# A change to a kernel

A Trainium2 kernel in Tile. Each change is traced through the code before it is run; then its result is given, and at the end why.

## The inputs

From the reference program:

~~~python
D_MODEL = 1024
BATCH = 1
SEQ = 1024
DEPTH = 1
D_SSM = 384
SSM_GROUP = 16
N_SSM_GROUPS = D_SSM // SSM_GROUP
SSM_STATE = 64
POOL_WINDOWS = (2, 4, 8, 16)
N_POOL_GROUPS = len(POOL_WINDOWS)
POOL_GROUP = 64
D_POOL = N_POOL_GROUPS * POOL_GROUP
MAX_WINDOW = max(POOL_WINDOWS)
SGU_HEADS = 6
SGU_HEAD_DIM = 64
D_SGU = SGU_HEADS * SGU_HEAD_DIM
CHUNK = 128
D_MIX = D_SSM + D_POOL + D_SGU
D_IN = D_SSM + D_POOL + 2 * D_SGU
D_FF = ((8 * D_MODEL // 3 + 255) // 256) * 256
EPS = 1e-6
kernel_name = "hybrid_s5_pool_sgu_trunk"
_first_inputs = setup_inputs
_narrow_inputs = setup_inputs
~~~

The reference program's inputs, by name, type and shape:

~~~text
x: float32 [1, 1024, 1024]
g_mix: float32 [1, 1024]
w_in: float32 [1, 1024, 1408]
A_re: float32 [1, 24, 64]
A_im: float32 [1, 24, 64]
log_dt: float32 [1, 24]
B_re: float32 [1, 24, 64, 16]
B_im: float32 [1, 24, 64, 16]
C_re: float32 [1, 24, 16, 64]
C_im: float32 [1, 24, 16, 64]
D_skip: float32 [1, 384]
w_glu: float32 [1, 384, 384]
b_glu: float32 [1, 384]
w_pool: float32 [1, 4, 64, 64]
pool_scale: float32 [1, 256]
sgu_ln_g: float32 [1, 384]
sgu_ln_b: float32 [1, 384]
w_spatial: float32 [1, 6, 128, 128]
b_spatial: float32 [1, 6, 128]
w_out: float32 [1, 1024, 1024]
g_ffn: float32 [1, 1024]
w_gate: float32 [1, 1024, 2816]
w_up: float32 [1, 1024, 2816]
w_down: float32 [1, 2816, 1024]
g_final: float32 [1024]
~~~

## The kernel

This version passes the check below. Parts that the changes do not touch are left out, as marked.

~~~python
import math
from contextlib import ExitStack
import numpy as np
import concourse.bass as bass
import concourse.tile as tile
from concourse import mybir
from concourse._compat import with_exitstack
F32 = mybir.dt.float32
F32R = mybir.dt.float32r
I32 = mybir.dt.int32
AF = mybir.ActivationFunctionType
ALU = mybir.AluOpType
PSUM = bass.MemoryType.PSUM
P = 128
D = 1024
NT = 1024
KD = D // P
DFF = 2816
NF = DFF // P
D_SSM = 384
G = 24
CH = 16
NS = 64
L = 8
EPS = 1e-6
WINDOWS = (2, 4, 8, 16)
NCW, NCR, NCC, NDO, NDR = (int(v) for v in '0,1,6,9,24'.split(","))
N4, N5, NSB, NWO = (int(v) for v in '11,9,4,6'.split(","))
SEQ = '0v1woBu2uuup'
SEQ2 = 'aVYqYYAGb'
KA = [int(c) for c in '567']
KB = [k for k in (3, 4, 0, 1, 2, 5, 6, 7) if k not in KA]
ENG = dict(e.split(":") for e in 'sq:0,wq:001,tc:101,ts:010,m1:101,m2:001,ps:01010,vl:100,ln:0,wl:0,wo:0,vq:000,vv:111,vs:000,t1:0000,t2:0110,T2:0010,T3:0010,T4:0000,gs:1111,fl:0001,cq:0,pw:1,gz:0001,rs:0000,dg:0,am:00,fg:1001,fa:0011'.split(","))
NVT = 2
NWARM = 11
NTAIL = 4
@with_exitstack
def trunk(ctx: ExitStack, tc: tile.TileContext, A, O):
    nc = tc.nc
    V, S, GP, PE, SY = nc.vector, nc.scalar, nc.gpsimd, nc.tensor, nc.sync
    mult, add, sub = ALU.mult, ALU.add, ALU.subtract
    def en(key, i=0, default="0"):
        v = ENG.get(key, default)
        return GP if v[i % len(v)] == "1" else V
    def behind(first, *later):
        for i in later:
            tc.add_manual_dep(i.ins, first.ins.name, mybir.DependencyInfo(mybir.DependencyClass.NoSync, mybir.DependencyReason.DATA), reason="order")
    const = ctx.enter_context(tc.tile_pool(name="const", bufs=1))
    dram = ctx.enter_context(tc.tile_pool(name="dram", bufs=1, space=bass.MemoryType.DRAM))
    sc4, scK, scR = ExitStack(), ExitStack(), ExitStack()
    kst = scK.enter_context(tc.tile_pool(name="kst", bufs=1, side="right"))
    bigp = sc4.enter_context(tc.tile_pool(name="bigp", bufs=1))
    s4 = sc4.enter_context(tc.tile_pool(name="s4", bufs=N4))
    s5 = sc4.enter_context(tc.tile_pool(name="s5", bufs=N5))
    x1d = dram.tile([P, 8, 2, 512], F32, name="x1d")
    actd = dram.tile([NF // 2, 7, P, 512], F32, name="actd")
    td = dram.tile([NF // 2, 4, P, 512], F32, name="td")
    def slot(shape, dt, name):
        return s4.tile(shape, dt, tag="s4", name=name)
    def slot5(shape, dt, name):
        return s5.tile(shape, dt, tag="s5", name=name)
    ident = const.tile([P, P], F32, tag="ident", name="ident")
    ones = const.tile([P, P], F32, tag="ones", name="ones")
    pcol = const.tile([P, 32], F32, tag="pcol", name="pcol")
    ssm = kst.tile([P, 3, G], F32, tag="ssm", name="ssm")
    S.dma_start(pcol, A["pcol"])
    GP.memset(ones, 1.0)
    warm = const.tile([P, 1], F32, tag="warm", name="warm")
# ... lines 69 to 71 left out
    def rsqrt(dst, src, shape, pool, eng):
        bits = pool.tile(shape, I32, tag="rs_i", name="rs_i", bufs=2)
        t = pool.tile(shape, F32, tag="rs_t", name="rs_t", bufs=2)
        vh = pool.tile(shape, F32, tag="rs_v", name="rs_v", bufs=2)
        V.tensor_scalar(bits, src.bitcast(I32), -0.5, float(0x5F3759DF), mult, add)
        eng.tensor_scalar(vh, src, -0.5, None, mult)
        y = bits.bitcast(F32)
        for it in range(3):
            eng.tensor_tensor(t, y, y, mult)
            eng.tensor_tensor(t, t, vh, mult)
            o = dst if it == 2 else y
            eng.scalar_tensor_tensor(o, t, 1.5, y, add, mult)
    def inv_rms(dst, ss, pool, rest=None, e=V):
        bits = pool.tile([P, 1], I32, tag="ir_i", name="ir_i", bufs=3)
        t = pool.tile([P, 1], F32, tag="ir_t", name="ir_t", bufs=3)
        vh = pool.tile([P, 1], F32, tag="ir_v", name="ir_v", bufs=3)
# ... lines 88 to 97 left out
    def sm(name, dt=F32):
        return kst.tile([P, G], dt, tag="sm_" + name, name="sm_" + name)
# ... lines 100 to 117 left out
    def sincos(sn, cs, th, e):
        k, r, z, h, m, n, t, u = (sm(x) for x in ("sk", "sr", "sz", "sh", "smm", "snn", "st", "su"))
        RND = 12582912.0
# ... lines 121 to 152 left out
    pw = kst.tile([P, 2, 9, G], F32, tag="pw", name="pw")
    pw_r, pw_i = pw[:, 0], pw[:, 1]
    pw_is = kst.tile([P, 8, G], F32, tag="pw_is", name="pw_is")
    mag8 = sm("mag8")
    f_re, f_ims = sm("fre"), sm("fims")
    ecs = kst.tile([P, 8, 2, G], F32, tag="ecs", name="ecs")
    ec, es = ecs[:, :, 0], ecs[:, :, 1]
    def ssm_params():
# ... lines 161 to 188 left out
        t4, u4 = (kst.tile([P, 2, 4, G], F32, tag="pt_" + x, name="pt_" + x) for x in "tu")
# ... lines 190 to 206 left out
    def csquare(e, z, o):
        sq, d = (kst.tile([P, 2, G], F32, tag="q_" + x, name="q_" + x) for x in "sd")
# ... lines 209 to 220 left out
    def state_in(i):
# ... lines 222 to 224 left out
        def bb(t):
            return t[:, gs].unsqueeze(2).to_broadcast([P, G8, L, CH])
        def bw(t):
            return t[:, 0:8, gs].rearrange("p t g -> p g t").unsqueeze(3).to_broadcast([P, G8, L, CH])
# ... lines 229 to 231 left out
        for q in range(2):
            pw = py(f"wtr{i}{q}")
            for g in range(4):
                PE.transpose(pw[:, g * P:(g + 1) * P], wp[:, q * 4 + g].rearrange("p s c -> p (s c)"), ident)
            S.copy(w[:, q * 4:q * 4 + 4], pw.rearrange("p (g m) -> p g m", g=4))
        return w
# ... lines 238 to 258 left out
    xhl = [bigp.tile([P, 2, KD // 2, NT], F32R, tag=f"big{i}", name=f"xhl{i}") for i in range(2)]
    def xs(hl, k, c):
        return xhl[k // 4][:, hl, k % 4, c]
    psA = ExitStack()
    ps = psA.enter_context(tc.tile_pool(name="ps", bufs=1, space=PSUM))
    def pm(name, shape=(P, 512)):
        return ps.tile(list(shape), F32, tag="pm", name=name, bufs=4)
    def py(name, shape=(P, 512)):
        return ps.tile(list(shape), F32, tag="py", name=name, bufs=2)
    def px(name, shape=(P, 512)):
        return ps.tile(list(shape), F32, tag="px", name=name, bufs=2)
    scA = ExitStack()
    scV, scO = ExitStack(), ExitStack()
    pv = scV.enter_context(tc.tile_pool(name="pv", bufs=1))
    pa = scA.enter_context(tc.tile_pool(name="pa", bufs=1, side="right"))
    def mm3(out, lh, ll, rh, rl, start, stop, more=False):
        PE.matmul(out, lh, rh, start=start, stop=False, skip_group_check=more)
        PE.matmul(out, lh, rl, start=False, stop=False, skip_group_check=more)
        return PE.matmul(out, ll, rh, start=False, stop=stop, skip_group_check=more)
    def load_w(k, c0, n, e, eh=S):
        raw = pa.tile([P, 384], F32, tag="wraw", name=f"wraw{c0}_{k}", bufs=3)
        SY.dma_start(raw[:, :n], A["w_in"][k * P:(k + 1) * P, c0:c0 + n])
        w = pa.tile([P, 2, 384], F32R, tag="w3", name=f"w{c0}_{k}", bufs=8)
        (S.copy if eh is S else eh.tensor_copy)(w[:, 0, :n], raw[:, :n])
        e.tensor_tensor(w[:, 1, :n], raw[:, :n], w[:, 0, :n], sub)
        return w
    wm = py("warm")
    for i in range(NWARM):
        PE.matmul(wm[:, 0:P], ones, ones, start=True, stop=True)
    zap = [(pm if i < 4 else px)(f"za{i}") for i in range(6)]
    sqs = slot([P, NT], F32, "sqs")
    par = slot5([P, 2, G, CH], F32, "parB")
    btmp = slot5([P, 2, G, CH], F32, "btmp")
    for k in range(KD):
# ... lines 293 to 297 left out
        if k == 0:
            S.dma_start(ssm, A["ssm"])
            S.dma_start(ident, A["ident"])
            S.dma_start(par, A["sB"][:, 0:2])
        for c in halves:
# ... lines 303 to 311 left out
        for m in range(3):
            for h in range(2):
                ms, hs = slice(m * P, (m + 1) * P), slice(h * 512, (h + 1) * 512)
                mm3(zap[m * 2 + h], w[:, 0, ms], w[:, 1, ms], xs(0, k, hs), xs(1, k, hs), k == 0, k == KD - 1)
    zdram = dram.tile([D_SSM, 8, P], F32, name="zdram")
    zf = [slot([P, 8, P], F32, f"zf{m}") for m in range(3)]
    def zhalf(m, h):
        return zf[m].rearrange("p s j -> p j s")[:, h * 64:(h + 1) * 64]
    with tc.high_priority():
        for i in range(6):
            S.copy(zhalf(i // 2, i % 2), zap[i].rearrange("p (j s) -> p j s", s=8))
        pq = py("ssq", (P, 8))
        for n in range(8):
            PE.matmul(pq[:, n:n + 1], sqs[:, n * P:(n + 1) * P], ones[:, 0:1], start=True, stop=True)
        rstd = kst.tile([P, 8], F32, tag="rstd", name="rstd")
        msq = kst.tile([P, 8], F32, tag="msq", name="msq")
        V.tensor_scalar(msq, pq, 1.0 / D, EPS, mult, add)
        rsqrt(rstd, msq, [P, 8], const, V)
        dg = slot([P, 8, P], F32, "dg")
        V.tensor_tensor(dg, ident.unsqueeze(1).to_broadcast([P, 8, P]), rstd.unsqueeze(2).to_broadcast([P, 8, P]), mult)
        rsb = slot([P, NT], F32, "rsb")
        spread = []
        for hb in range(2):
            pr = py(f"rsb{hb}")
            for n in range(4):
                spread.append(PE.matmul(pr[:, n * P:(n + 1) * P], ones, dg[:, hb * 4 + n], start=True, stop=True))
            S.copy(rsb[:, hb * 512:(hb + 1) * 512], pr)
        for m in range(3):
# ... lines 340 to 345 left out
    bq = kst.tile([P, 2, G, CH], F32, tag="bq", name="bq")
    def bcc(a):
        return a.unsqueeze(2).to_broadcast([P, G, CH])
# ... lines 349 to 355 left out
    def load_u(i, slot5=slot5):
        u = slot5([P, G8, P], F32, f"u{i}")
        for s in range(8):
            src = zdram[i * P:(i + 1) * P, s].rearrange("(g c) j -> c g j", c=CH)
            (SY if s % 2 else S).dma_start(u[(7 - s) * CH:(8 - s) * CH], src)
        return u
    wsr = slot([P, 6, P], F32, "wsr")
    msk = pa.tile([P, P], F32, tag="msk", name="msk")
# ... lines 364 to 369 left out
    def swap(dst, src):
        SY.dma_start(dst[0:64], src[64:128])
        S.dma_start(dst[64:128], src[0:64])
    def scan_block(i):
# ... lines 374 to 379 left out
        for q in range(2):
            pxx = py(f"x{i}{q}")
            for g in range(4):
                gl = q * 4 + g
                PE.matmul(pxx[:, g * P:(g + 1) * P], w[:, gl], u[:, gl], start=True, stop=True)
            S.copy(h[:, q * 4:q * 4 + 4, 1:], pxx.rearrange("p (g m) -> p g m", g=4)[:, :, 0:P - 1])
        swap(hs, h)
# ... lines 387 to 398 left out
    def yt(k, h):
        if (k, h) not in yT:
            yT[k, h] = slot([P, 2, 512], F32R, f"yT{k}_{h}")
        return yT[k, h]
    def z_b():
        wb = [load_w(k, 384, 256, en('wl', k, '1')) for k in range(KD)]
        for m in range(2):
            ub.append(slot([P, NT], F32, f"ub{m}"))
            for h in range(2):
                pz = pm(f"zb{m}{h}")
                for k in range(KD):
                    ms, hs = slice(m * P, (m + 1) * P), slice(h * 512, (h + 1) * 512)
                    mm3(pz, wb[k][:, 0, ms], wb[k][:, 1, ms], xs(0, k, hs), xs(1, k, hs), k == 0, k == KD - 1)
                V.tensor_tensor(ub[m][:, hs], pz, rsb[:, hs], mult)
    wpr = pa.tile([P, 2, P], F32, tag="wpr", name="wpr")
    wph = kst.tile([P, 2, 2, P], F32R, tag="wph", name="wph")
    pinv = kst.tile([P, 2, 16], F32, tag="pinv", name="pinv")
# ... lines 416 to 419 left out
    def shifted_sum(e, dst, src, d, p0):
        e.tensor_tensor(dst[p0:, d:], src[p0:, d:], src[p0:, 0:NT - d], add)
        V.tensor_copy(dst[p0:, 0:d], src[p0:, 0:d])
    def pool_mix(m):
# ... lines 424 to 434 left out
        for h in range(2):
# ... lines 436 to 438 left out
            GP.tensor_tensor(phl[:, 1], w2[:, hs], phl[:, 0], sub)
            pz = px(f"pl{m}{h}")
            mm3(pz, wph[:, 0, m], wph[:, 1, m], phl[:, 0], phl[:, 1], True, True)
            y = yt(3 + m, h)
            S.mul(y[:, 0], pz, pscale[:, m:m + 1])
            V.scalar_tensor_tensor(y[:, 1], pz, pscale[:, m:m + 1], y[:, 0], mult, sub)
    lngb = pv.tile([P, 2, 384], F32, tag="lngb", name="lngb")
    S.dma_start(lngb, A["lngb"])
    st6 = kst.tile([P, 8, 6], F32, tag="st6", name="st6")
    mv = kst.tile([P, 8, 2], F32, tag="mv", name="mv")
    lrs = kst.tile([P, 8], F32, tag="lrs", name="lrs")
    wv, wu, mx = [], [], []
    def z_v(b):
# ... lines 452 to 454 left out
        vt = pv.tile([P, 4, 384], F32, tag="vt", name=f"vt{b}", bufs=NVT)
        for n in range(4 * b, 4 * b + 4):
            pz = pm(f"zv{n}")
            c = slice(n * P, (n + 1) * P)
            for k in range(KD):
                last = mm3(pz[:, 0:384], xs(0, k, c), xs(1, k, c), wv[k][:, 0], wv[k][:, 1], k == 0, k == KD - 1)
            if n == 0:
                behind(last, *spread)
            v = vt[:, n % 4]
            S.activation(v, pz[:, 0:384], AF.Gelu_apprx_tanh, scale=rstd[:, n:n + 1])
# ... lines 465 to 479 left out
        for h in range(6):
            pz = px(f"sp{h}{b}")
            c = slice((h % 2) * 64, (h % 2) * 64 + 64)
            mm3(pz[:, 0:256], wsh[:, h], wsl[:, h], vhl[h // 2][:, 0, :, c], vhl[h // 2][:, 1, :, c], True, True)
            S.activation(mx[h // 2][:, bs, c], pz[:, 0:256].rearrange("p (n d) -> p n d", n=4), AF.Identity, bias=bsp[:, h:h + 1])
    def z_u(n):
        if not wu:
            wu.extend(load_w(k, 640, 384, en('wl', k, '1')) for k in range(KD))
        pz = pm(f"zu{n}")
        c = slice(n * P, (n + 1) * P)
        for k in range(KD):
            mm3(pz[:, 0:384], xs(0, k, c), xs(1, k, c), wu[k][:, 0], wu[k][:, 1], k == 0, k == KD - 1)
        gu = pa.tile([P, 384], F32, tag="gu", name=f"gu{n}", bufs=2)
        S.activation(gu, pz[:, 0:384], AF.Gelu_apprx_tanh, scale=rstd[:, n:n + 1])
        pt = px(f"yc{n}", (P, 384))
        for i in range(3):
            V.tensor_tensor(gu[:, i * P:(i + 1) * P], gu[:, i * P:(i + 1) * P], mx[i][:, n], mult)
            PE.transpose(pt[:, i * P:(i + 1) * P], gu[:, i * P:(i + 1) * P], ident)
        h, c = n // 4, slice((n % 4) * P, (n % 4) * P + P)
        for i in range(3):
            y = yt(5 + i, h)
            S.copy(y[:, 0, c], pt[:, i * P:(i + 1) * P])
            V.tensor_tensor(y[:, 1, c], pt[:, i * P:(i + 1) * P], y[:, 0, c], sub)
    nwo = nwt = 0
    def wo_tile(name):
        nonlocal nwt
        nwt += 1
        return (po if (nwt - 1) % 6 < 3 else pb).tile([P, 2, 512], F32R, tag="wo", name=name, bufs=3)
    def load_wo(k, h):
        nonlocal nwo
        nwo += 1
        if nwo <= 3:
            raw = slot5([P, 2, 512], F32, f"oraw{k}_{h}")[:, 0]
        else:
            raw = pb.tile([P, 512], F32, tag="oraw", name=f"oraw{k}_{h}", bufs=2)
        SY.dma_start(raw, A["w_out"][k * P:(k + 1) * P, h * 512:(h + 1) * 512])
        w = wo_tile(f"wo{k}_{h}")
        S.copy(w[:, 0], raw)
        en('wo', k).tensor_tensor(w[:, 1], raw, w[:, 0], sub)
        return w
    un = 0
    for st in SEQ:
# ... lines 522 to 525 left out
        elif st in "vw":
            z_v("vw".index(st))
            if st == "w":
                scV.close()
                po = scO.enter_context(tc.tile_pool(name="po", bufs=1, reuse_waits="tile"))
# ... lines 531 to 540 left out
    pb = scB.enter_context(tc.tile_pool(name="pb", bufs=1, reuse_waits="tile"))
    sb = scB.enter_context(tc.tile_pool(name="sb", bufs=NSB, reuse_waits="tile"))
    def slotb(shape, dt, name):
        return sb.tile(shape, dt, tag="sb", name=name)
    x1 = {}
    def x1v(n, h):
        return x1[n][:, h]
    def out_tile(ks, w, h, n, first):
        pz = pm(f"wo{h}{n}{int(first)}")
        c = slice((n % 4) * P, (n % 4) * P + P)
        for q, k in enumerate(ks):
            y = yt(k, n // 4)
            mm3(pz, y[:, 0, c], y[:, 1, c], w[k][:, 0], w[k][:, 1], q == 0, q == len(ks) - 1)
        V.tensor_tensor(x1v(n, h), pz, x1v(n, h), add)
    def out_part_a(ks, h):
        w = {k: load_wo(k, h) for k in ks} if h else wa0
        for n in range(8):
            if h == 0:
                x1[n] = slot5([P, 2, 512], F32, f"x1_{n}")
                SY.dma_start(x1[n], A["xtok"][:, n].rearrange("p (h d) -> p h d", h=2))
            out_tile(ks, w, h, n, True)
    def out_part_b(ks, after):
        for h in range(2):
            w = {k: load_wo(k, h) for k in ks}
            for n in range(8):
                out_tile(ks, w, h, n, False)
                after(n, h)
    parc = slotb([P, 2, G, CH], F32, "parC")
    dsk = slotb([CH, G, CH], F32, "dsk")
    S.dma_start(parc, A["sB"][:, 2:4])
    S.dma_start(dsk, A["dskip"])
    bigS = bigp.tile([P, 8192], F32, tag="big0", name="bigS")
    vv = bigS[:, 0:3456].rearrange("p (g t c) -> p g t c", g=G, t=9)
    tt = bigS[:, 3456:6528].rearrange("p (g m) -> p g m", g=G)
    vq = bigS[:, 6528:6528 + 1152].rearrange("p (g t c) -> p g t c", g=G8, t=9)
    kall = bigS[0:CH, 6528:6528 + 1536].rearrange("p (g m) -> p g m", g=G // 2)
    def s5_weights():
        GP.tensor_scalar(parc[:, 0], parc[:, 0], sgn, -1.0, mult, mult)
        for i in range(3):
            gs = slice(i * G8, (i + 1) * G8)
            def bc(t):
                return t[:, gs].unsqueeze(2).to_broadcast([P, G8, 9, CH])
            def bw(t):
                return t[:, :, gs].rearrange("p t g -> p g t").unsqueeze(3).to_broadcast([P, G8, 9, CH])
            en('vv', i, '1').tensor_tensor(vv[:, gs], bc(parc[:, 0]), bw(pw_r), mult)
            en('vq', i).tensor_tensor(vq, bc(parc[:, 1]), bw(pw_i), mult)
            en('vs', i).tensor_tensor(vv[:, gs], vv[:, gs], vq, sub)
        GP.memset(tt, 0.0)
        GP.tensor_tensor(dsk, dsk, ident[0:CH, 0:CH].unsqueeze(1).to_broadcast([CH, G, CH]), mult)
        for hf in range(2):
            for q in range(3):
                pk = py(f"k{hf}{q}")
                for g in range(4):
                    gg = hf * 12 + q * 4 + g
                    PE.matmul(pk[0:CH, g * P:(g + 1) * P], bq[:, 0, gg], vv[:, gg, 0:8].rearrange("p t c -> p (t c)"), start=True, stop=True)
                S.copy(kall[:, q * 4:q * 4 + 4], pk[0:CH].rearrange("p (g m) -> p g m", g=4))
            GP.tensor_tensor(kall[:, :, 0:CH], kall[:, :, 0:CH], dsk[:, hf * 12:hf * 12 + 12], add)
            for s in range(8):
                (SY if s % 2 else S).dma_start(tt[(7 - s) * CH:(8 - s) * CH, hf * 12:hf * 12 + 12, s * CH:], kall[:, :, 0:P - s * CH])
    gT = bigp.tile([P, 3, 2, NT], F32R, tag="big1", name="gT")
    def s5_out(i):
        u = load_u(i, slotb)
        yg = slotb([P, 8, P], F32, f"yg{i}")
        for q in range(2):
            pyy = py(f"y{i}{q}")
            for g in range(4):
                g8 = q * 4 + g
                gg = i * G8 + g8
                o = pyy[:, g * P:(g + 1) * P]
                PE.matmul(o, u[:, g8], tt[:, gg], start=True, stop=False)
                PE.matmul(o, hs_[i][:, g8], vv[:, gg, 1:9].rearrange("p t c -> p (t c)"), start=False, stop=True)
            ov = yg.rearrange("p s (g c) -> p g s c", c=CH)[:, q * 4:q * 4 + 4]
            S.activation(ov, pyy.rearrange("p (g s c) -> p g s c", g=4, s=8), AF.Gelu_apprx_tanh)
        for q in range(2):
            pt = px(f"gt{i}{q}")
            for s in range(4):
                PE.transpose(pt[:, s * P:(s + 1) * P], yg[:, q * 4 + s], ident)
            pv = pt.rearrange("p (s j) -> p s j", s=4)
            hv = gT[:, i, 0].rearrange("p (j s) -> p s j", s=8)[:, q * 4:q * 4 + 4]
            lv = gT[:, i, 1].rearrange("p (j s) -> p s j", s=8)[:, q * 4:q * 4 + 4]
            S.copy(hv, pv)
            V.tensor_tensor(lv, pv, hv, sub)
    def glu():
        wg = []
        for k in range(3):
            raw = pb.tile([P, 512], F32, tag="oraw", name=f"graw{k}", bufs=2)
            SY.dma_start(raw[:, 0:384], A["w_glu"][k * P:(k + 1) * P])
            w = wo_tile(f"wg{k}")
            S.copy(w[:, 0, 0:384], raw[:, 0:384])
            V.tensor_tensor(w[:, 1, 0:384], raw[:, 0:384], w[:, 0, 0:384], sub)
            wg.append(w)
        for h in range(2):
            hs = slice(h * 512, (h + 1) * 512)
            for m in range(3):
                pz = px(f"glu{h}{m}")
                ms = slice(m * P, (m + 1) * P)
                for k in range(3):
                    mm3(pz, wg[k][:, 0, ms], wg[k][:, 1, ms], gT[:, k, 0, hs], gT[:, k, 1, hs], k == 0, k == 2)
                t = slotb([P, 2, 512], F32, f"glt{h}{m}")
                S.activation(t[:, 0], pz, AF.Sigmoid, bias=b_glu[:, m:m + 1])
                GP.tensor_tensor(t[:, 1], gT[:, m, 0, hs], gT[:, m, 1, hs], add)
                V.tensor_tensor(t[:, 0], t[:, 0], t[:, 1], mult)
                y = yt(m, h)
                S.copy(y[:, 0], t[:, 0])
                V.tensor_tensor(y[:, 1], t[:, 0], y[:, 0], sub)
    wd = A["w_down"].rearrange("(p q r) c -> p q r c", q=2, r=P)
    a, b = slice(0, 512), slice(512, 1024)
    class Rights:
        def __init__(o, k):
            o.p, h = divmod(k, 2)
            o.c, o.n = slice(h * 256, h * 256 + 256), f"{o.p}{h}"
        def load(o, e, first):
            o.r = [tr.tile([P, 2, 256], F32, tag=f"t{q}", name=f"t{q}_{o.n}") for q in range(2)]
            o.x = tr.tile([P, 256], F32, tag="x", name=f"tx_{o.n}")
            for q, r in enumerate(o.r):
                i = e.dma_start(r, wd[o.p, q].rearrange("r (q c) -> r q c", q=2)[:, :, o.c])
                if first is not None:
                    behind(first, i)
        def sums(o, first):
            r0, r1 = o.r
            behind(first, V.tensor_tensor(o.x, r0[:, 1], r1[:, 1], add))
            behind(first, V.tensor_tensor(r0[:, 1], r0[:, 1], r0[:, 0], add))
            V.tensor_tensor(r1[:, 1], r1[:, 1], r0[:, 1], add)
            V.tensor_tensor(r1[:, 0], r1[:, 0], r1[:, 1], add)
        def store(o, e, first):
            r0, r1 = o.r
            for d, t in ((td[o.p, 2, :, o.c], o.x), (td[o.p, 3, :, o.c], r0[:, 1]), (td[o.p, 0:2, :, o.c].rearrange("q r c -> r q c"), r1)):
                i = e.dma_start(d, t)
                if first is not None:
                    behind(first, i)
    yi = 0
    for st in SEQ2:
        if st == "V":
            s5_weights()
        elif st == "Y":
            s5_out(yi)
            yi += 1
        elif st in "aA":
            out_part_a(KA, "aA".index(st))
        elif st in "pq":
            pool_mix("pq".index(st))
        elif st == "G":
            glu()
    bb = [bigp.tile([P, 2, 4, NT], F32R, tag=f"big{1 - i}", name=f"bb{i}") for i in range(2)]
    vec = const
    gffn = []
    def ffn_norm(n, h):
        if (n, h) == (0, 0):
            gffn.append(slot([P, 2, 512], F32, "gffn"))
            S.dma_start(gffn[0], A["g_ffn"])
            g0.load()
            g1.load()
        for q in range(2):
            S.activation(jk, x1[n][:, h, q * 256:q * 256 + 256], AF.Square, accum_out=ssf[:, q, h, n:n + 1])
        SY.dma_start(x1d[:, n, h], x1[n][:, h])
        if not h:
            if n in (3, 4):
                (g0, g1)[n - 3].prep("A1")
            elif n in (5, 6):
                (g0, g1)[n - 5].diffs()
        elif n % 2:
            ffn_pair(n - 1)
    def turned(name, q, blocks):
        pt = (py if q % 2 else px)(name)
        for i, t in enumerate(blocks):
            PE.transpose(pt[:, i * P:(i + 1) * P], t, ident)
        return pt
    def into_bb(name, h, t, c):
        pt = turned(name, h, [t[:, q * P:(q + 1) * P] for q in range(4)]).rearrange("p (k t) -> p k t", k=4)
        S.copy(bb[h][:, 0, :, c], pt)
        V.tensor_tensor(bb[h][:, 1, :, c], pt, bb[h][:, 0, :, c], sub)
    def ffn_pair(n):
        ms, r = (crx.tile([P, 2], F32, tag=f"p{x}2", name=f"p{x}2_{n}", bufs=2) for x in "mr")
        m4 = crx.tile([P, 2, 2], F32, tag="pm4", name=f"pm4_{n}", bufs=2)
        V.tensor_tensor(m4, ssf[:, 0, :, n:n + 2], ssf[:, 1, :, n:n + 2], add)
        V.tensor_tensor(ms, m4[:, 0], m4[:, 1], add)
        V.tensor_scalar(ms, ms, 1.0 / D, EPS, mult, add)
        rsqrt(r, ms, [P, 2], const, V)
        for j in (n, n + 1):
            V.scalar_tensor_tensor(x1[j], x1[j], r[:, j - n:j - n + 1], gffn[0], mult, mult)
        for j in (n, n + 1):
            c = slice(j * P, (j + 1) * P)
            if n < 4:
                into_bb(f"h2t{j}0", 0, x1[j][:, 0], c)
                into_bb(f"h2t{j}1", 1, x1[j][:, 1], c)
                continue
            lo, hi = x1[j - 4], x1[j]
            V.tensor_tensor(lo[:, 0], hi[:, 0], lo[:, 0], sub)
            V.tensor_tensor(hi[:, 0], hi[:, 1], hi[:, 0], sub)
            into_bb(f"h2t{j}1", 1, hi[:, 1], c)
            into_bb(f"h2t{j}0", 0, lo[:, 0], c)
        if n >= 4:
            for j in (n, n + 1):
                V.tensor_tensor(x1[j][:, 1], x1[j][:, 1], x1[j - 4][:, 0], sub)
                V.tensor_tensor(x1[j - 4][:, 1], x1[j - 4][:, 1], x1[j][:, 1], sub)
    scK.close()
    crx = scR.enter_context(tc.tile_pool(name="crx", bufs=4, side="right", reuse_waits="tile"))
    jk = crx.tile([P, 256], mybir.dt.bfloat16, tag="jk", name="jk", bufs=1)
    ssf = crx.tile([P, 2, 2, 8], F32, tag="ssf", name="ssf", bufs=1)
    def split(src, n, name, slot5):
        hi, lo = (slot5([P, NT], F32R, x + name)[:, 0:n] for x in "hl")
        S.copy(hi, src)
        V.tensor_tensor(lo, src, hi, sub)
        return hi, lo
    class Half:
        def __init__(o, p, j, late, gate=None):
            o.p, o.j, o.P, o.w, o.late, o.gate = p, j, {}, {}, late, gate
            o.n = f"{p}{j}"
            o.raw = o.s3 = False
        def load(o):
            o.r = [crx.tile([P, NT], F32, tag="r", name=f"r{q}{o.n}") for q in range(2)]
            for q in (0, 1):
                o.ld = SY.dma_start(o.r[q], A["w_gu"][2 * o.p + q, :, o.j])
        def split(o, src, wn):
            if o.p == 0 and wn + o.n in ("S100", "S101", "S400"):
                hl = ct.tile([P, NT], F32R, tag="t", name=wn + o.n)
            else:
                hl = slot5([P, NT], F32R, wn + o.n)
            hi, lo = hl[:, 0:512], hl[:, 512:]
            S.copy(hi, src)
            V.tensor_tensor(lo, src, hi, sub)
            o.w[wn] = hi, lo
        def prep(o, wn):
            r1, r2 = o.r
            a, b = slice(0, 512), slice(512, 1024)
            if wn == "A1":
                h, l = split(r1, NT, "a" + o.n, slot5 if o.p else slotb)
                o.w["A11"], o.w["A12"] = (h[:, a], l[:, a]), (h[:, b], l[:, b])
                return
            o.diffs()
            if not o.raw:
                o.raw = True
                o.s2 = tr.tile([P, 512], F32, tag="s2", name=f"s2{o.n}", bufs=2)
                V.tensor_tensor(o.s2, r2[:, b], r1[:, a], sub)
                V.tensor_tensor(r1[:, b], r1[:, b], o.s2, sub)
            if wn == "S1":
                V.tensor_tensor(r2[:, a], r2[:, a], r2[:, b], add)
            o.split(dict(S1=r2[:, a], S2=o.s2, S3=r1[:, a], S4=r1[:, b], A22=r2[:, b])[wn], wn)
        def diffs(o):
            if not o.s3:
                o.s3 = True
                r1, r2 = o.r
                a = slice(0, 512)
                V.tensor_tensor(r1[:, a], r1[:, a], r2[:, a], sub)
        def prod(o, i, wn, bn):
            bank = {2: "Z", 7: "Y", 4: "Y", 6: "Y" if o.late else "X"}.get(i, "X")
            first = bank not in o.P
            if first:
                o.P[bank] = ((px if o.j else py) if bank == ("Y" if o.p else "Z") else pm)(f"{bank}{o.n}")
            pz = o.P[bank]
            h, l = o.w[wn]
            for kt in range(4):
                ks = slice(kt * P, (kt + 1) * P)
                rh, rl = b_op(bn, kt)
                mm3(pz, h[:, ks], l[:, ks], rh, rl, first and kt == 0, kt == 3, bank in "XY")
            return pz
        def fin(o, q, s):
            t = o.c[q][:, s]
            if o.j == 0:
                S.activation(t, t, AF.Silu)
            else:
                g = o.gate.c[q][:, s]
                if q:
                    V.scalar_tensor_tensor(g, g, -1.0, t, mult, mult)
                else:
                    V.tensor_tensor(g, g, t, mult)
        def sum(o, q, s, pz):
            t = o.c[q][:, s]
            o.last = V.tensor_tensor(t, pz, t, add)
            o.fin(q, s)
        def step(o, i):
            a, b = slice(0, 512), slice(512, 1024)
            pz = o.prod(i, *{1: ("A11", "B11"), 2: ("A12", "B21"), 5: ("S1", "T1"), 6: ("S2", "T2"), 7: ("S3", "T3"), 4: ("A22", "T4"), 3: ("S4", "B22")}[i])
            if i == 1:
                o.c = [cc.tile([P, NT], F32, tag="c", name=f"c{q}{o.n}") for q in range(2)]
            c1, c2 = o.c
            if o.late:
                if i == 1:
                    S.copy(c2[:, a], pz)
                elif i == 2:
                    o.last = V.tensor_tensor(c1[:, a], pz, c2[:, a], add)
                    o.fin(0, a)
                elif i == 5:
                    S.copy(c2[:, b], pz)
                elif i in (6, 3):
                    if o.raw == "both":
                        o.sum(0, b, pz)
                    else:
                        S.copy(c1[:, b], pz)
                        o.raw = "both"
                else:
                    o.sum(1, b if i == 7 else a, pz)
            elif i in (1, 6, 7):
                S.copy({1: c1[:, a], 6: c2[:, a], 7: c2[:, b]}[i], pz)
            elif i in (2, 5, 4):
                o.sum(*{2: (0, a), 5: (1, b), 4: (1, a)}[i], pz)
            elif o.j == 0:
                S.activation(c1[:, b], pz, AF.Silu)
            else:
                g = o.gate.c[0][:, b]
                o.last = V.tensor_tensor(g, pz, g, mult)
    g0 = Half(0, 0, True)
    g1 = Half(0, 1, True, g0)
    out_part_b(KB, ffn_norm)
    scB.close()
    scO.close()
    scC = ExitStack()
    scC.push(scR)
    ct = scC.enter_context(tc.tile_pool(name="ct", bufs=3, reuse_waits="tile"))
    cc = scC.enter_context(tc.tile_pool(name="cc", bufs=NCC, reuse_waits="tile"))
    tr = scC.enter_context(tc.tile_pool(name="tr", bufs=1, reuse_waits="tile"))
    tt_ = {}
    def b_op(name, kt):
        if name == "B11":
            return bb[0][:, 0, kt, 0:512], bb[0][:, 1, kt, 0:512]
        if name == "T1":
            return bb[0][:, 0, kt, 512:], bb[0][:, 1, kt, 512:]
        if name == "B21":
            return bb[1][:, 0, kt, 0:512], bb[1][:, 1, kt, 0:512]
        if name == "B22":
            return bb[1][:, 0, kt, 512:], bb[1][:, 1, kt, 512:]
        t = tt_[name, kt]
        return t[:, 0], t[:, 1]
    ntt = 0
    def t_slot(name):
        nonlocal ntt
        ntt += 1
        return slot([P, 2, 512], F32R, name) if ntt <= N4 else ct.tile([P, 2, 512], F32R, tag="t", name=name)
    def t_ops():
        for name, base, h in (("T2", 4, 1), ("T4", 0, 1), ("T3", 4, 0)):
            for kt in range(4):
                pt = turned(f"{name}{kt}", kt, [x1[base + i][:, h, kt * P:(kt + 1) * P] for i in range(4)])
                e = t_slot(f"{name}_{kt}")
                tt_[name, kt] = e
                S.copy(e[:, 0], pt)
                V.tensor_tensor(e[:, 1], pt, e[:, 0], sub)
    def lefts(p, g, u):
        a, b = slice(0, 512), slice(512, 1024)
        c1, c2, d1, d2 = *g.c, *u.c
        V.tensor_tensor(d1[:, b], c1[:, a], c1[:, b], add)
        V.tensor_tensor(c1[:, b], c1[:, b], c2[:, b], add)
        V.tensor_tensor(d1[:, a], c1[:, a], c1[:, b], add)
        V.tensor_tensor(d2[:, a], d1[:, a], c2[:, a], add)
        e = GP if p == NF // 2 - 1 else S
        for q, t in ((0, c1), (2, c2), (4, d1)):
            e.dma_start(actd[p, q:q + 2].rearrange("q r c -> r q c"), t.rearrange("r (q c) -> r q c", q=2))
        e.dma_start(actd[p, 6], d2[:, a])
    NH = NF
    E = NH - 2
    H = [g0, g1]
    for k in range(2, NH):
        H.append(Half(*divmod(k, 2), k >= E, H[k - 1] if k % 2 else None))
    R = [Rights(k) for k in range(NH)]
    seq = [(k, i) for k in (0, 1) for i in (1, 2)] + [(k, i) for i in (5, 3, 6, 7, 4) for k in (0, 1)]
    seq += [(k, i) for k in range(2, E) for i in (1, 2, 6, 7, 5, 4, 3)]
    seq += [(k, i) for k in (E, E + 1) for i in (1, 2, 5)] + [(k, i) for i in (6, 7, 4, 3) for k in (E, E + 1)]
    use = {1: "A1", 2: "A1", 5: "S1", 6: "S2", 7: "S3", 4: "A22", 3: "S4"}
    preps = []
    for k, i in seq:
        if (k, use[i]) not in preps:
            preps.append((k, use[i]))
    lastuse = {(k, use[i]): (k, i) for k, i in seq}
    own = [(0, "A1"), (1, "A1"), (0, "S1"), (1, "S1"), (0, "S4")]
    places = [lastuse[kw] for kw in preps if kw not in own for _ in range(2 if kw[1] == "A1" else 1)]
    done, at, made = set(), 0, {0: 0, 1: 0}
    ld = None
    def ahead():
        nonlocal at, ld
        while preps:
            k, w = preps[0]
            n = 0 if (k, w) in own else 2 if w == "A1" else 1
            if n and at and "T" not in done:
                return
            if any(q >= N5 and places[q - N5] not in done for q in range(at, at + n)):
                return
            preps.pop(0)
            at += n
            if w != "A1" or k > 1:
                H[k].prep(w)
            made[k] = made.get(k, 0) + 1
            if made[k] == 6 and k + 2 < NH:
                H[k + 2].load()
                ld = H[k + 2].ld
    def middle(k):
        q, first = (SY, ld) if k < E else (GP, None)
        if k:
            R[k - 1].sums(H[k - 1].last)
            R[k - 1].store(q, first)
        R[k].load(q, first)
        if k > 1 and k % 2 == 0:
            lefts(k // 2 - 1, H[k - 2], H[k - 1])
    ld = H[1].ld
    ahead()
    for k, i in seq:
        H[k].step(i)
        done.add((k, i))
        if (k, i) == (1, 2):
            t_ops()
            done.add("T")
        ahead()
        if i == (5 if k >= E else 6):
            middle(k)
    lefts(NF // 2 - 1, H[E], H[E + 1])
    R[NH - 1].sums(H[E + 1].last)
    R[NH - 1].store(GP, None)
    psA.close()
    scC.close()
    sc4.close()
    def dpool(name, bufs):
        return ctx.enter_context(tc.tile_pool(name=name, bufs=bufs, reuse_waits="tile"))
    dr, do, dm = dpool("dr", 1), dpool("do", 9), dpool("dm", 1)
    pd = ctx.enter_context(tc.tile_pool(name="pd", bufs=8, space=PSUM, reuse_waits="tile"))
    cs = {}
    for i in range(2):
        for h in range(2):
            cs[i, h] = dm.tile([P, 4, 512], F32, tag=f"c{i}{h}", name=f"c{i}{h}")
    uu = [dm.tile([P, 2, 512], F32, tag=f"uu{n}", name=f"uu{n}") for n in range(4)]
    junk = dm.tile([P, 512], F32, tag="junk", name="junk")
    gfin = dm.tile([P, 2, 512], F32, tag="gfin", name="gfin")
    fss = vec.tile([P, 8, 2], F32, tag="fss", name="fss")
    LEFT = {1: 0, 5: 1, 2: 2, 4: 3, 6: 4, 7: 5, 3: 6}
    def right(i, p):
        if i in (1, 2, 3):
            return wd[p, int(i > 1), :, b if i == 3 else a]
        return td[p, {4: 0, 6: 1, 7: 2, 5: 3}[i]]
    def ops(i, p):
        t = early.pop((i, p))
        tv = t.rearrange("p (q c) -> p q c", q=2)
        h, l = (do.tile([P, 2, 512], F32R, tag="o", name=f"o{y}{i}_{p}") for y in "hl")
        S.copy(h, tv)
        V.tensor_tensor(l, tv, h, sub)
        return [(h[:, q], l[:, q]) for q in range(2)]
    def square(c, ss):
        S.activation(junk, c, AF.Square, accum_out=ss)
    def final_lo():
        ms, r = (vec.tile([P, 4], F32, tag=f"f{x}4", name=f"f{x}4") for x in "mr")
        V.tensor_tensor(ms, fss[:, 0:4, 0], fss[:, 0:4, 1], add)
        V.tensor_scalar(ms, ms, 1.0 / D, EPS, mult, add)
        rsqrt(r, ms, [P, 4], vec, V)
        for n in range(4):
            o, rn = uu[n], r[:, n:n + 1]
            for h in range(2):
                if ENG.get("fl", "0011")[n] == "1":
                    S.activation(o[:, h], cs[0, h][:, n], AF.Copy, scale=rn)
                    GP.tensor_tensor(o[:, h], o[:, h], gfin[:, h], mult)
                else:
                    V.scalar_tensor_tensor(o[:, h], cs[0, h][:, n], rn, gfin[:, h], mult, mult)
            (SY if n % 2 else S).dma_start(O["out"][:, n], o)
    def final_hi(n):
        o = uu[n]
        r = vec.tile([P, 1], F32, tag="rr", name=f"fr{n}", bufs=3)
        if en('fg', n, '1111') is GP:
            GP.tensor_tensor(o[:, 0], cs[1, 0][:, n], gfin[:, 0], mult)
        inv_rms(r, fss[:, 4 + n, 0:1], vec, fss[:, 4 + n, 1:2], en('fh', n, '0000'))
        S.activation(o[:, 1], cs[1, 1][:, n], AF.Copy, scale=r)
        if n == 3:
            S.dma_start(O["out"][:, 4 + n, 512:], o[:, 1])
        if en('fg', n, '1111') is GP:
            if en('fa', n, '0000') is GP:
                S.activation(o[:, 0], o[:, 0], AF.Copy, scale=r)
            else:
                V.tensor_scalar(o[:, 0], o[:, 0], r, None, mult)
        else:
            V.scalar_tensor_tensor(o[:, 0], cs[1, 0][:, n], r, gfin[:, 0], mult, mult)
        if n == 3:
            SY.dma_start(O["out"][:, 4 + n, 0:512], o[:, 0])
        else:
            SY.dma_start(O["out"][:, 4 + n], o.rearrange("p h d -> p (h d)"))
    SLOTS = (15, 14, 13, 12, 11, 10, 9, 8, 26, 22, 19, 18, 25, 21, 17, 16, 24, 23, 20, 7, 6, 5, 4, 3, 2, 1, 0)
    ORDER = (1, 2, 5, 6, 3, 7, 4)
    NP = NF // 2
    todo = [(i, p) for i in ORDER for p in range(NP)]
    early = {}
    place = {SLOTS[m]: ip for m, ip in enumerate(todo[:len(SLOTS)])}
    for v in range(len(SLOTS)):
        i, p = place[v]
        early[i, p] = dr.tile([P, NT], F32, tag=f"r{v}", name=f"d{i}_{p}")
    for m, (i, p) in enumerate(todo):
        if m >= len(SLOTS):
            early[i, p] = dr.tile([P, NT], F32, tag=f"r{SLOTS[m % len(SLOTS)]}", name=f"d{i}_{p}")
        SY.dma_start(early[i, p][:, a], actd[p, LEFT[i]])
        t = SY.dma_start(early[i, p][:, b], right(i, p))
        for r, h in {11: ((0, 0),), 24: ((0, 1), (1, 1)), 36: ((1, 0),)}.get(m, ()):
            behind(t, SY.dma_start(cs[r, h], x1d[:, 4 * r:4 * r + 4, h]))
        if m == 40:
            SY.dma_start(gfin, A["g_final"])
    def acc(c, x, op=add):
        V.tensor_tensor(c, c, x, op)
    def evac(i, n, pz):
        c11, c12, c21, c22, s = cs[0, 0][:, n], cs[0, 1][:, n], cs[1, 0][:, n], cs[1, 1][:, n], uu[n][:, 0]
        if i == 1:
            S.copy(s, pz)
            acc(c11, pz)
        elif i == 2:
            acc(c11, pz, sub)
            square(c11, fss[:, n, 0:1])
        elif i == 5:
            acc(c12, pz, sub)
            acc(c22, pz)
        elif i == 6:
            acc(s, pz, sub)
            acc(c12, s, sub)
        elif i == 3:
            acc(c12, pz, sub)
            square(c12, fss[:, n, 1:2])
        elif i == 7:
            acc(s, pz)
            acc(c22, s)
            acc(c21, s, sub)
            square(c22, fss[:, 4 + n, 1:2])
            GP.tensor_scalar(fss[:, 4 + n, 1:2], fss[:, 4 + n, 1:2], D * EPS, None, add)
            GP.tensor_tensor(c22, c22, gfin[:, 1], mult)
        else:
            acc(c21, pz, sub)
            square(c21, fss[:, 4 + n, 0:1])
            final_hi(n)
    for i in ORDER:
        pz = [pd.tile([P, 512], F32, tag="pd", name=f"q{i}{n}") for n in range(4)]
        tail = NTAIL if i == ORDER[-1] else 1
        order = [(q, n) for q in range(NP - tail) for n in range(4)]
        order += [(q, n) for n in range(4) for q in range(NP - tail, NP)]
        op = {}
        for q, n in order:
            if q not in op:
                op[q] = ops(i, q)
            if tail > 1 and q == NP - tail and n == 0:
                for m in range(1, tail):
                    op[q + m] = ops(i, q + m)
                final_lo()
            l, r = op[q]
            c = slice(n * P, (n + 1) * P)
            mm3(pz[n], l[0][:, c], l[1][:, c], r[0], r[1], q == 0, q == NP - 1)
            if q == NP - 1:
                evac(i, n, pz[n])
def layout(i):
    f = np.float32
    a = {}
    x = np.asarray(i["x"], f)[0]
    a["xT"] = x.reshape(NT, KD, P).transpose(2, 1, 0)
    a["xtok"] = x.reshape(8, P, D).transpose(1, 0, 2)
    a["w_in"] = i["w_in"][0]
# ... lines 1082 to 1091 left out
    a["mask"] = np.triu(np.ones((P, P), f))
    a["ident"] = np.eye(P, dtype=f)
    pc = np.zeros((P, 32), f)
    pc[:, 0:8] = i["g_mix"][0].reshape(KD, P).T
# ... lines 1096 to 1109 left out
    are, aim = i["A_re"][0].T, i["A_im"][0].T
# ... lines 1111 to 1117 left out
def unlayout(o):
    return np.ascontiguousarray(np.asarray(o).transpose(1, 0, 2).reshape(1, NT, D))
def kernel(**inputs):
    import concourse.bacc as _bacc
    from concourse.bass_utils import run_bass_kernel_spmd as _run
    nc = _bacc.Bacc("TRN2", target_bir_lowering=False, num_devices=1)
    arrays = layout({k: np.asarray(v) for k, v in inputs.items()})
    A = {k: nc.dram_tensor(f"in_{k}", v.shape, mybir.dt.from_np(v.dtype), kind="ExternalInput").ap() for k, v in arrays.items()}
    O = {"out": nc.dram_tensor("out_0_dram", (P, 8, D), F32, kind="ExternalOutput").ap()}
    with tile.TileContext(nc, schedule_with_timeline_sim=True) as tc:
        trunk(tc, A, O)
    r = _run(nc, [{f"in_{k}": v for k, v in arrays.items()}], core_ids=[0])
    return unlayout(r.results[0]["out_0_dram"])
~~~

## The check

Each version is built for the chip and then run in the instruction-level simulator with its race detector on. The run must end, and the outputs must be finite and agree with the reference within bounds. A version can fail by a data race, a semaphore race, a deadlock, NaN or inf, wrong values, a read of memory that it has not written, or a refusal by the build. The simulator fills memory that was never written with NaN and refuses most reads of bytes that still belong to an earlier tile. Tile gives a tile its slot at its first write; tiles of one tag take their slots in the order in which the code first writes them, while other ready work may be reordered; a deadlock over slots is found when the kernel is built.

## Change 1, to the kernel above

~~~diff
--- before.py
+++ after.py
@@ -683,7 +683,7 @@
             glu()
     bb = [bigp.tile([P, 2, 4, NT], F32R, tag=f"big{1 - i}", name=f"bb{i}") for i in range(2)]
     vec = const
-    gffn = []
+    gffn, turns = [], []
     def ffn_norm(n, h):
         if (n, h) == (0, 0):
             gffn.append(slot([P, 2, 512], F32, "gffn"))
@@ -703,7 +703,7 @@
     def turned(name, q, blocks):
         pt = (py if q % 2 else px)(name)
         for i, t in enumerate(blocks):
-            PE.transpose(pt[:, i * P:(i + 1) * P], t, ident)
+            turns.append(PE.transpose(pt[:, i * P:(i + 1) * P], t, ident))
         return pt
     def into_bb(name, h, t, c):
         pt = turned(name, h, [t[:, q * P:(q + 1) * P] for q in range(4)]).rearrange("p (k t) -> p k t", k=4)
@@ -792,7 +792,7 @@
             for kt in range(4):
                 ks = slice(kt * P, (kt + 1) * P)
                 rh, rl = b_op(bn, kt)
-                mm3(pz, h[:, ks], l[:, ks], rh, rl, first and kt == 0, kt == 3, bank in "XY")
+                o.mm = mm3(pz, h[:, ks], l[:, ks], rh, rl, first and kt == 0, kt == 3, bank in "XY")
             return pz
         def fin(o, q, s):
             t = o.c[q][:, s]
@@ -934,8 +934,13 @@
     for k, i in seq:
         H[k].step(i)
         done.add((k, i))
+        if (k, i) == (0, 2):
+            zlast = H[0].mm
         if (k, i) == (1, 2):
+            assert len(turns) == 64
+            behind(zlast, *turns[48:64])
             t_ops()
+            behind(H[1].mm, *turns[64:80])
             done.add("T")
         ahead()
         if i == (5 if k >= E else 6):
~~~

### Trace

1. Hunks in order.
 - Hunk 1 adds an empty list `turns` beside `gffn`.
 - Hunk 2 makes `turned` append each `PE.transpose` to `turns`; its PSUM tags stay `py`/`px`.
 - Hunk 3 keeps the last matmul of a product as `o.mm`.
 - Hunk 4 saves `zlast = H[0].mm` after step (0,2). At (1,2) it asserts `len(turns) == 64` and puts `turns[48:64]` behind `zlast`. After `t_ops()` it puts `turns[64:80]` behind `H[1].mm`. No shape, byte or tag changes; only orderings are added.

2. Names and the count. `turns` is bound before `out_part_b(KB, ffn_norm)` runs any transposes. `ffn_norm` calls `ffn_pair(n - 1)` for h = 1 and odd n, so with 0, 2, 4, 6. Each pair does two j, each j two `into_bb`, each of those four transposes: 4 × 2 × 2 × 4 = 64. No other printed call to `turned` comes before `t_ops`. The assertion holds.

3. `o.mm`: `mm3` ends with `return PE.matmul(out, ll, rh, ...)`, so `o.mm` is the instruction for kt = 3. `seq` opens (0,1), (0,2), (1,1), (1,2); thus `zlast` is the last matmul of product (0,2), and `H[1].mm` at its use is that of (1,2).

4. Which transposes are 48 to 63? Eight per j, so j = 6 and 7, all from `ffn_pair(6)`. With n = 6 the branch n >= 4 runs, and the order is `h2t61`, `h2t60`, `h2t71`, `h2t70`. `into_bb` passes h as q, and `(py if q % 2 else px)(name)` gives `py` to h2t61 and h2t71, `px` to h2t60 and h2t70.

5. Direction of the edge. `behind(first, *later)` loops `for i in later: tc.add_manual_dep(i.ins, first.ins.name, ...)`. In `sums`, `behind(first, V.tensor_tensor(...))` receives the already traced `H[k - 1].last` as `first`, so the later ones are held until `first`. The four tiles of step 4 are therefore to be transposed after `zlast`, though the code writes them well before it. A backward edge of this kind is not in itself a fault: `behind(last, *spread)` in `z_v` has one too.

6. Does product (0,2) read anything these transposes produce? `step(2)` uses "A12" and "B21". B21 is `bb[1][:, 0, kt, 0:512]` and its low part: columns 0 to 511, so j = 0 to 3. The j = 6 and 7 columns are 768 to 1023. A12 comes from the weights through `g0.prep("A1")`, called in `ffn_norm` at n = 3. There is no cycle through data.

7. Does it share a PSUM ring with them? In `prod` with i = 2, `bank` is "Z" and `first` is true. The pool is `(px if o.j else py) if bank == ("Y" if o.p else "Z") else pm`. For Half(0,0), o.p = 0 makes the compared string "Z", which is equal, and o.j = 0 selects `py`. So tile `Z00` has tag "py", `bufs=2`.

8. The `py` ring by hand at that place: ..., h2t41, h2t51, h2t61, h2t71, Z00. Product (0,1) takes bank X from `pm`, and the preps use no PSUM, so Z00 directly follows h2t71. With two slots, Z00 takes the slot that h2t61 gives up, after h2t61's transposes and the `S.copy` and subtraction that evacuate it. Tiles of one tag are first written in the code's order, so the first matmul into Z00 comes after the first transposes of h2t61 and h2t71.

9. Closing the chain: the h2t61 transposes wait for `zlast`; `zlast` writes Z00 after Z00's first matmul; that matmul needs its slot, which waits for h2t61 to be written, read and released. This is a cycle on every schedule. It cannot be escaped by reordering, since Z00 may not overtake h2t61 in the tag's order. The `spread` precedent differs: its `last` writes `zv0` in tag `pm`, while `spread` writes `rsb*` in `py`.

10. Remaining edges. `turns[64:80]` are T2's four tiles, traced after `H[1].step(2)`. Z01 is in `px` (o.j = 1) and is written before T2's `px` tiles in code order. That edge runs forward and closes no cycle. The px tiles h2t60 and h2t70 wait for `zlast` too, but that only hangs on step 9.

11. Weighing: no race or wrong value can be met, as the scheduler cannot place the j = 6, 7 transposes nor Z00. The cycle over the two `py` slots is certain and should be reported as a deadlock when the kernel is built. No left-out line touches it. Forecast: deadlock.

Verdict before the run: it deadlocks (chance of passing: 4 in 100).

### Result

The version deadlocked.

~~~text
DeadlockException: Deadlock detected!
Tile r010_3333 (needed by I-3335, InstDMACopy from kernel.py::753) is waiting for a slot of tag 'r' of pool 'crx' (bufs=4); all of that tag's slots are held by r000_2566, r001_2570, r100_2567, r101_2571.
If the tiles on a line above must be live at the same time, raise bufs= for their tag or give some of them another tag.
  line 1132, in kernel: with tile.TileContext(nc, schedule_with_timeline_sim=True) as tc:
~~~

## Trying a fix

Step 9 found this fault: Z00 queues behind h2t61 in "py" (bufs=2), whose transposes wait for zlast. So r000_2566 to r101_2571, the four 'r' tiles of H[0] and H[1], stay held and r010_3333 of H[2] starves. Z00 needs a ring free of held transposes: "pm", since "px" carries h2t60 and h2t70.

~~~diff
--- before.py
+++ after.py
@@ -787,5 +787,5 @@
             first = bank not in o.P
             if first:
-                o.P[bank] = ((px if o.j else py) if bank == ("Y" if o.p else "Z") else pm)(f"{bank}{o.n}")
+                o.P[bank] = ((px if o.j else py) if bank == ("Y" if o.p else "Z") and (o.p or o.j) else pm)(f"{bank}{o.n}")
             pz = o.P[bank]
             h, l = o.w[wn]
~~~

Z00 now follows X00 in "pm" and waits only for evacuations of output tiles, which need none of turns[48:64]. The "pm" order becomes X00, Z00, X01, Y00, Y01: five tiles in four slots, yet Y01 starts at (1,6), after Z00 and X00 are finished. Z01 stays in "px" behind h2t60, which zlast then releases. The remaining risk is a changed schedule that exposes a wait among the pools reusing space; it seems small. Chance of passing: 87 in 100.

The patched version passed the check.

The patch cures the fault: the run passes with both added edges kept, though not run on a chip. Its cost is in "pm": the product tiles of H[0] and H[1] there are now five in four slots, where they were four. The forecast's "waits only for evacuations of output tiles" holds for the slot; the first matmul also needs its "A12" and "B21" operands. Untested: `zlast` could name product (0,1), already in "pm", which would hold the transposes behind less.

## Why change 1 failed

Deciding rule: tiles of one tag are first written in code order, and a slot is reused only after its release. The order of first writes comes from the check's text, and the wait for a held slot from the message; the cycle comes from the code. Before the change the same banks were safe because no edge held these transposes behind a product whose tile had to wait for them.

On a chip. The build stops while the instructions are being ordered, so no program exists and nothing reaches a chip.

The trace in hindsight. Steps 7 to 9 decided it, and they hold. Recounted: 4 pairs × 2 token blocks × 2 `into_bb` × 4 transposes = 64, and indices 48 to 63 are j = 6 and 7. The comparison in step 9 with `spread` also holds: `zv0` uses `pm`, `rsb0` and `rsb1` use `py`. The trace did not foresee that the message would name tag 'r' of `crx`, a downstream wait. By the printed code, the remaining splits that read those 'r' tiles need `s5` slots, and eight of the nine are held by the `x1` tiles, whose last reads in `t_ops` come behind the stuck transposes. Step 10 is borne out: the patched version leaves `Z01` in `px`, keeps both added edges and passes, so neither the T2 edge nor the held `px` tiles close a cycle there.

To carry over. When an ordering edge holds instructions behind one that the code writes later, check whether that later instruction, through its own tile or through anything it depends on, waits for a slot whose release needs the held instructions. This applies to SBUF pools too, not to PSUM alone. The tag in the deadlock message may be only a downstream victim.
